# A change to a kernel

A Trainium2 kernel in Tile. Each change is traced through the code before it is run; then its result is given, and at the end why.

## The inputs

From the reference program:

~~~python
D_MODEL = 2048
BATCH = 1
SEQ = 512
DEPTH = 1
PLE_DIM = 256
HEAD_DIM = 128
ATTN_HEADS = 8
RET_HEADS = 8
ATTN_WIDTH = ATTN_HEADS * HEAD_DIM
RET_WIDTH = RET_HEADS * HEAD_DIM
MIX_WIDTH = ATTN_WIDTH + RET_WIDTH
IN_COLS = 3 * ATTN_WIDTH + 4 * RET_WIDTH
D_FF = -(-(8 * D_MODEL) // (3 * 256)) * 256
MOBA_BLOCK = 256
MOBA_TOPK = 3
MOBA_Q_CHUNK = 32
RET_CHUNK = 128
ROPE_THETA = 10000.0
RMS_EPS = 1e-6
NEG_INF = -1e30
kernel_name = "hymba_moba_retnet_hybrid_layer"
_drawn_inputs = setup_inputs
def setup_inputs(seed: int = 0) -> dict:
    key = jax.random.key(seed)
    ks = jax.random.split(key, 20)
    f32 = jnp.float32
    nrm = lambda k, shape, fan: jax.random.normal(k, shape, f32) * (fan ** -0.5)
    gain = lambda k, shape: 1.0 + 0.05 * jax.random.normal(k, shape, f32)
    return {
        "x": jax.random.normal(ks[0], (BATCH, SEQ, D_MODEL), f32),
        "p": jax.random.normal(ks[1], (DEPTH, BATCH, SEQ, PLE_DIM), f32),
        "g_mix": gain(ks[2], (DEPTH, D_MODEL)),
        "w_in": nrm(ks[3], (DEPTH, D_MODEL, IN_COLS), D_MODEL),
        "q_norm": gain(ks[4], (DEPTH, HEAD_DIM)),
        "k_norm": gain(ks[5], (DEPTH, HEAD_DIM)),
        "g_ret": gain(ks[6], (DEPTH, RET_WIDTH)),
        "w_o": nrm(ks[7], (DEPTH, MIX_WIDTH, D_MODEL), MIX_WIDTH),
        "g_ffn": gain(ks[8], (DEPTH, D_MODEL)),
        "w_gate": nrm(ks[9], (DEPTH, D_MODEL, D_FF), D_MODEL),
        "w_up": nrm(ks[10], (DEPTH, D_MODEL, D_FF), D_MODEL),
        "w_down": nrm(ks[11], (DEPTH, D_FF, D_MODEL), D_FF),
        "g_ple": gain(ks[12], (DEPTH, D_MODEL)),
        "w_ple_gate": nrm(ks[13], (DEPTH, D_MODEL, D_MODEL), D_MODEL),
        "b_ple_gate": 0.01 * jax.random.normal(ks[14], (DEPTH, D_MODEL), f32),
        "w_ple_proj": nrm(ks[15], (DEPTH, PLE_DIM, D_MODEL), PLE_DIM),
    }
def setup_inputs(seed=0):
    import zlib
    import numpy as np
    out = dict(_drawn_inputs(seed))
    spreads = {}
    factors = {'q_norm': 8.0, 'k_norm': 8.0, 'g_ret': 2.746, 'g_ple': 23.881, 'b_ple_gate': 200.0}
    for name, (base, spread) in spreads.items():
        noise = np.random.default_rng([zlib.crc32(name.encode()), seed]).standard_normal(out[name].shape)
        drawn = base * np.exp(spread * noise) if base else spread * noise
        out[name] = __import__('jax').numpy.asarray(drawn.astype(out[name].dtype))
    for name, factor in factors.items():
        out[name] = (out[name] * factor).astype(out[name].dtype)
    return out
~~~

## The kernel

This version passes the check below. Parts that the changes do not touch are left out, as marked.

~~~python
import math
from contextlib import ExitStack
import numpy as np
import concourse.bass as bass
import concourse.tile as tile
from concourse import mybir
from concourse._compat import with_exitstack
F32 = mybir.dt.float32
F32R = mybir.dt.float32r
BF16 = mybir.dt.bfloat16
AF = mybir.ActivationFunctionType
ALU = mybir.AluOpType
AX = mybir.AxisListType
P = 128
T = 512
D = 2048
NB = T // P
NC = D // P
NS = D // 512
HD = 128
NPAIR = 4
DFF = 5632
FS = DFF // 512
EPS = 1e-6
NEG = -1e30
SCALE = 1.0 / math.sqrt(HD)
@with_exitstack
def layer_kernel(ctx, tc, x, xT, pT, g_mix, wqk, w_vg, qk_norm, g_ret, w_ow, g_ffn,
                 w_gu, w_dn, g_ple, w_pl, b_pg, w_pp,
                 ident_c, rope_c, ropeT_c, decay_c, mask_c, out):
    nc = tc.nc
    PSUM = bass.MemoryType.PSUM
    def pool(name, bufs=1, side="left", **kw):
        return tc.tile_pool(name=name, bufs=bufs, side=side, reuse_waits="tile", **kw)
    consts = ctx.enter_context(tc.tile_pool(name="consts", bufs=1))
    stat = ctx.enter_context(tc.tile_pool(name="stat", bufs=4))
    rawq = ctx.enter_context(tc.tile_pool(name="rawq", bufs=4))
    wq = ctx.enter_context(tc.tile_pool(name="wq", bufs=3))
    tp_p = ctx.enter_context(tc.tile_pool(name="tp_p", bufs=2, space=PSUM))
    dram = ctx.enter_context(tc.tile_pool(name="dram", bufs=1, space=bass.MemoryType.DRAM))
    def split(H, L, src, scale=None):
        if scale is None:
            nc.scalar.activation(H, src, AF.Copy)
            nc.vector.tensor_tensor(L, src, H.bitcast(F32), op=ALU.subtract)
        else:
# ... lines 46 to 55 stand in the diff
        nc.vector.tensor_tensor(o, a, b, op=ALU.add)
    def power(dst, src, n):
        nc.gpsimd.tensor_tensor(dst, src, neghalf[:, :1].to_broadcast([P, n]), op=ALU.pow)
    def rstd_of(ssq, r):
        nc.vector.tensor_reduce(r, ssq, axis=AX.X, op=ALU.add)
        nc.vector.tensor_scalar(r, r, 1.0 / D, EPS, op0=ALU.mult, op1=ALU.add)
        power(r, r, NB)
# ... lines 63 to 69 stand in the diff
    gm = consts.tile([P, NC], F32)
    gf = consts.tile([P, NC], F32)
    gp = consts.tile([P, NC], F32)
    gr = consts.tile([P, 8], F32)
    nc.vector.memset(neghalf, -0.5)
    nc.scalar.dma_start(gm, g_mix)
    ssq = [stat.tile([P, NB, NS], F32, name=f"ssq{i}", bufs=1) for i in range(3)]
    rstd = [stat.tile([P, NB], F32, name=f"rstd{i}", bufs=1) for i in range(3)]
    ORDER = ["1", "5", "6", "3", "7", "2", "4"]
    def kept(name, n):
        return {p: dram.tile([P, n + 2 if p == "4" and n == 4 else n, 2, 256], F32R, name=f"{name}_{p}")
                for p in ORDER}
    KG = [8, 8, 6]
    s_mix = kept("mix", 8)
    s_h2 = kept("h2", 4)
    s_a = [kept(f"a{i}", n) for i, n in enumerate(KG)]
    s_h3 = kept("h3", 4)
    xd = [[dram.tile([P, NS, T], F32, name=f"x{i}_{b}") for b in range(NB)] for i in range(4)]
    ppd = [dram.tile([P, NS, T], F32, name=f"pp_{b}") for b in range(NB)]
    vd = [dram.tile([P, NB, 2, 1024], F32R, name=f"v_{i}") for i in range(2)]
    sgd = dram.tile([P, NB, 1024], F32, name="sg")
    BANK = {"1": "X", "5": "Z", "6": "Y", "3": "Z", "7": "Y", "2": "X", "4": "Y"}
# ... lines 92 to 97 left out
    pools = {}
    def later(n, fn):
        due.setdefault(now[0] + n, []).append(fn)
    def run(before=lambda i: None):
        i = -3
        while i < len(steps) or due:
            now[0] = i
            before(i)
            for n, act in ((2, "extract"), (3, "add"), (0, "multiply")):
                if 0 <= i + n < len(steps):
                    g, p, u = steps[i + n]
                    getattr(g, act)(p, u)
            for fn in due.pop(i, []):
                fn()
            i += 1
        steps.clear()
    def ev_tile(tag, bufs=2, shape=(P, T), name=None, dt=F32):
        return pools["ev"].tile(list(shape), dt, name=name or tag, tag=tag, bufs=bufs)
    def factors(a0, a1, sink):
        lo, hi = slice(0, 256), slice(256, 512)
        t = [ev_tile("t", 2, (P, 2, 256)) for _ in range(2)]
        s1, s2, s3, s4 = t[0][:, 0], t[0][:, 1], t[1][:, 0], t[1][:, 1]
        made = {"1": a0[:, lo], "5": s1, "6": s2, "3": s4, "7": s3, "2": a1[:, lo], "4": a1[:, hi]}
        first = {"5": lambda: sub(s1, a0[:, hi], a1[:, hi]), "6": lambda: sub(s2, a0[:, lo], s1),
                 "3": lambda: sub(s4, a1[:, lo], s2), "7": lambda: sub(s3, a1[:, hi], s2)}
        for p in ORDER:
            if p in first:
                first[p]()
            H, L, end = sink(p)
# ... lines 127 to 136 left out
    def factor_tile(p):
        return pools.get("s" + p, pools["s"]).tile(
            [P, 8, 2, 256], F32R, name="s" + p, tag="s" + p)
# ... lines 140 to 146 left out
    class Group:
        def __init__(self, src, units, tiles, evac, order=None, after=lambda p: None, ready=lambda p, u: None):
# ... lines 149 to 154 left out
        def load(self, q, u):
            t = rawq.tile([P, 2, T], F32, name="raw", tag={"11": "l1", "12": "bd"}.get(q, "c"))
            nc.sync.dma_start(t, self.src(int(q[0]) - 1, int(q[1]) - 1, self.units[u]))
            self.raw[q, u] = t
        def load_next(self, q, u):
            if self.next is not None:
                n, m = len(self.units), len(self.next.units)
                for v in [u] + (list(range(n, m)) if u == n - 1 else []):
                    if v < m:
                        self.next.load(q, v)
        def add(self, p, u):
            r = lambda q: self.raw[q, u]
            if p == "5":
                plus(r("11"), r("11"), r("12"))
            elif p == "6":
                plus(r("11"), r("11"), r("22"))
            elif p == "7":
                plus(r("12"), r("12"), r("22"))
                self.load("21", u)
            elif p == "4":
                plus(r("11"), r("11"), r("21"))
                self.load_next("22", u)
        def extract(self, p, u):
            wh = wq.tile([P, 2, T], F32R, name="wh", tag="wh")
            wl = wq.tile([P, 2, T], F32R, name="wl", tag="wl")
            split(wh, wl, self.raw[SOURCE[p], u])
            self.w[p, u] = wh, wl
            if p == "4":
                self.load_next("11", u)
            elif p == "7":
                self.load_next("12", u)
            self.ready(p, u)
        def multiply(self, p, u):
            wh, wl = self.w.pop((p, u))
# ... lines 189 to 195 stand in the diff
            for b in range(2):
                at = slice(b * P, (b + 1) * P)
                for c in range(2):
                    s = self.tiles[p][:, 2 * u + c]
                    mm3(self.bank[k][b], s[:, 0, at], s[:, 1, at], wh[:, c, :], wl[:, c, :],
                        first and c == 0, last and c == 1, p in "237")
            if last:
                self.after(p)
                self.evac(self, p)
    def chained(groups):
        for a, b in zip(groups, groups[1:]):
            a.next = b
        for q in ("11", "12", "22"):
            for u in range(len(groups[0].units)):
                groups[0].load(q, u)
    def evacuate(finish, ahead=None):
        def evac(g, p):
            X, Y, Z = (g.bank.get(k) for k in "XYZ")
            quarter = QUARTER.get(p)
            early = [ahead(*quarter, b) if quarter and ahead else None for b in range(2)]
            def go():
                if p == "1":
                    g.e1 = [ev_tile("e1") for _ in range(2)]
                elif p == "5":
                    g.e5 = [ev_tile("e5") for _ in range(2)]
                elif p == "6":
                    g.v = [ev_tile("v") for _ in range(2)]
                for b in range(2):
                    if p == "1":
                        nc.scalar.activation(g.e1[b], X[b], AF.Copy)
                    elif p == "5":
                        nc.scalar.activation(g.e5[b], Z[b], AF.Copy)
                    elif p == "6":
                        sub(g.v[b], Y[b], g.e1[b])
                    elif p == "3":
                        plus(g.v[b], Z[b], g.v[b])
                        finish(*quarter, b, g.v[b], early[b])
                    elif p == "7":
                        sub(g.e1[b], Y[b], g.e1[b])
                        plus(g.e5[b], g.e5[b], g.e1[b])
                        finish(*quarter, b, g.e5[b], early[b])
                    elif p == "2":
                        finish(*quarter, b, X[b], early[b])
                    elif p == "4":
                        sub(g.e1[b], Y[b], g.e1[b])
                        finish(*quarter, b, g.e1[b], early[b])
            later(1 if p == "5" else 2, go)
        return evac
# ... lines 244 to 250 stand in the diff
        a1 = ev_tile("A")
        if gain is None:
            nc.scalar.activation(a1, tps[1], AF.Copy)
            factors(tps[0], a1, sink)
        else:
            a0 = ev_tile("A")
            nc.scalar.activation(a0, tps[0], AF.Copy, scale=gain(k0))
            nc.scalar.activation(a1, tps[1], AF.Copy, scale=gain(k0 + 1))
            factors(a0, a1, sink)
    def residual(n, i, units, old, new, turn):
        outs = {}
        def ahead(th, nh, b):
            t = ev_tile("g", 4, name="xin")
            nc.sync.dma_start(t, old(2 * th + b, 2 * n + nh))
            return t
        def finish(th, nh, b, part, t):
# ... lines 267 to 269 left out
            plus(o, part, t)
# ... lines 271 to 274 left out
            sq = ev_tile("A", name="sq")
            nc.scalar.activation(sq, o, AF.Square, accum_out=ssq[j][:, tb, s:s + 1])
            outs[tb, nh] = o
            if len([k for k in outs if k[1] == nh]) < NB:
                return
            for u in range(2):
# ... lines 281 to 285 left out
                wait = 1 + 2 * u if n == 0 else units - 2 + u if nh else 1 + u
# ... lines 287 to 293 left out
    h_ctx = ctx.enter_context(ExitStack())
# ... lines 295 to 311 left out
    idle = tp_p.tile([P, T], F32, name="tp", tag="tp")
    for _ in range(10):
        nc.tensor.matmul(idle, zeros[:, :P], zeros, start=True, stop=True)
    class Plain:
# ... lines 316 to 318 left out
        def load(self, u):
            self.raw[u] = rawq.tile([P, 2, T], F32, name="raw", tag="l1" if u < 4 else "c")
            nc.sync.dma_start(self.raw[u], wqk[0, u])
        def add(self, p, u):
            pass
        def extract(self, p, u):
            self.w[u] = [wq.tile([P, 2, T], F32R, name=n, tag=n) for n in ("wh", "wl")]
            split(*self.w[u], self.raw[u])
        def multiply(self, p, u):
            if u == 0:
                self.acc = [pools["chain"].tile([P, T], F32, name=k, tag=k) for k in ("Y0", "Y1", "Z0", "Z1")]
            wh, wl = self.w.pop(u)
            for b in range(NB):
                at = slice(b * P, (b + 1) * P)
# ... lines 333 to 337 left out
        def evac(self):
            for b in range(NB):
                t = ev_tile("o", 4, name="z0")
                nc.scalar.activation(t, self.acc[b], AF.Copy)
                nc.sync.dma_start(zd[b], t)
# ... lines 343 to 347 left out
        nc.scalar.activation(t, t, AF.Copy, scale=gm[:, k:k + 1])
        return t
    def first_factors(k):
# ... lines 351 to 353 left out
        s1, s2, s3, s4 = t[0][:, 0], t[0][:, 1], t[1][:, 0], t[1][:, 1]
# ... lines 355 to 362 left out
    def values(i):
        def finish(th, nh, b, part, _):
            tb = 2 * th + b
            H = ev_tile("o", 4, name="vH", dt=F32R)
            L = ev_tile("o", 4, name="vL", dt=F32R)
# ... lines 368 to 382 left out
    nc.sync.dma_start(ident, ident_c)
    nc.sync.dma_start(gf, g_ffn)
    nc.sync.dma_start(gp, g_ple)
    nc.sync.dma_start(gr, g_ret)
    def beside(i):
        if -2 <= i < NC // 2 - 2:
            for k in (2 * i + 4, 2 * i + 5):
                t = h_chunk(k)
                split(h[:, k, 0, :], h[:, k, 1, :], t)
            first.load(i + 2)
        if 2 <= i < 2 + NC // 2:
            first_factors(i - 2)
        for at, q in ((2, "11"), (3, "12"), (6, "22")):
            if i == at:
                for u in range(4):
                    groups[0].load(q, u)
        if 7 <= i < 23:
            b, s = divmod(i - 7, NS)
            t = ev_tile("o", 4, name="xn")
            nc.sync.dma_start(t, x[b * P:(b + 1) * P, s * T:(s + 1) * T])
            sq = ev_tile("o", 4, name="sq")
            nc.scalar.activation(sq, t, AF.Square, accum_out=ssq[0][:, b, s:s + 1])
        elif i == 23:
            rstd_of(ssq[0], rstd[0])
    run(beside)
    s_ctx.close()
    ev_ctx.close()
    chain_ctx.close()
# ... lines 411 to 456 stand in the diff
    nc.sync.dma_start(tab[0], rope_c)
    nc.sync.dma_start(mask, mask_c)
    nc.sync.dma_start(gain, bass.AP(tensor=qk_norm.tensor, offset=qk_norm.offset,
                                    ap=[[0, P], [HD, 2], [1, HD]]))
    rstd1 = rstd[0]
    rstd1sq = stat.tile([P, NB], F32, name="rstd1sq", bufs=1)
    nc.vector.tensor_tensor(rstd1sq, rstd1, rstd1, op=ALU.mult)
    def load_ropeT():
        t = ap.tile([P, 2, T], F32, name="ropeT", tag="rope")
        nc.sync.dma_start(t, ropeT_c)
        bc = rp_tile("bc")
        nc.scalar.activation(bc, over_partitions(rstd1), AF.Copy)
        nc.vector.tensor_tensor(t, t, bc[:, None, :].to_broadcast([P, 2, T]), op=ALU.mult)
        tab[0] = t
    def qk_pair():
        H = ap.tile([P, T], F32R, name="qkH", tag="qkH", bufs=4)
        L = ap.tile([P, T], F32R, name="qkL", tag="qkL", bufs=4)
        return H, L
    def v_of(i):
        v = ap.tile([P, NB, 2, 256], F32R, name="v", tag="v")
        j = i % NPAIR
        for b in range(NB):
            nc.sync.dma_start(v[:, b].bitcast(F32), vd[i // NPAIR][:, b, :, j * 256:(j + 1) * 256].bitcast(F32))
        return v
    def p_tiles():
        PH = ap.tile([P, 1664], F32R, name="PH", tag="PH")
        PL = ap.tile([P, 1664], F32R, name="PL", tag="PL")
        return PH, PL
    def weighted(v, ps, j):
        PH, PL = ps
        hd = slice(j * HD, (j + 1) * HD)
        o = at_p.tile([P, T], F32, name="at", tag="at")
        for kb in range(NB):
            q0 = min(kb, 2) * P
            at = slice(384 * kb + q0, 384 * kb + T)
            mm3(o[:, q0:], v[:, kb, 0, hd], v[:, kb, 1, hd], PH[:, at], PL[:, at], kb == 0, kb == NB - 1)
        return o
    def qk_attn(i):
        made = []
        def evac(b, acc):
            z = rp_tile("z", (P, 2, 2, HD))
            a4 = acc.rearrange("p (s h d) -> p s h d", s=2, h=2)
            nc.vector.tensor_tensor(z, a4, gain[:, :, None, :].to_broadcast([P, 2, 2, HD]), op=ALU.mult)
            ms = stat.tile([P, 4], F32, name="ms")
            m = rm_tile("m", (P, 4, 2, HD // 2))
            for j in range(4):
                nc.scalar.activation(m[:, j].rearrange("p u e -> p (u e)"), acc[:, j * HD:(j + 1) * HD],
                                     AF.Square, accum_out=ms[:, j:j + 1])
            nc.vector.tensor_scalar(ms, ms, rstd1sq[:, b:b + 1], 1.0 / HD, op0=ALU.mult, op1=ALU.mult)
            nc.vector.tensor_scalar(ms, ms, EPS, None, op0=ALU.add)
            rs = stat.tile([P, 4], F32, name="rs")
            power(rs, ms, 4)
            nc.vector.tensor_scalar(rs, rs, rstd1[:, b:b + 1], None, op0=ALU.mult)
            z3 = z.rearrange("p s h d -> p (s h) d")
            zh = z.rearrange("p s h (u e) -> p (s h) u e", u=2)
            sn = tab[0][:, 1, b, :].rearrange("p (u e) -> p u e", u=2)
            for u in range(2):
                nc.gpsimd.tensor_tensor(m[:, :, u, :], zh[:, :, 1 - u, :],
                                        sn[:, u:u + 1, :].to_broadcast([P, 4, HD // 2]), op=ALU.mult)
            nc.vector.tensor_tensor(z3, z3, tab[0][:, 0, b:b + 1, :].to_broadcast([P, 4, HD]), op=ALU.mult)
            nc.vector.tensor_tensor(z3, z3, m.rearrange("p f u e -> p f (u e)"), op=ALU.add)
            nc.vector.tensor_tensor(z3, z3, rs[:, :, None].to_broadcast([P, 4, HD]), op=ALU.mult)
            made.append(z)
        if i == 0:
            for b in range(NB):
                t = rm_tile("z0")
# ... lines 523 to 567 stand in the diff
            z = rm_tile("zr")
            nc.scalar.activation(z, acc, AF.Copy)
            m = rm_tile("mr")
            half = HD // 2
            nc.scalar.dma_start(m[:half], z[half:])
            nc.scalar.dma_start(m[half:], z[:half])
            cs, sn = tab[0][:, 0, :], tab[0][:, 1, :]
            nc.vector.tensor_tensor(z, z, cs, op=ALU.mult)
            nc.vector.tensor_tensor(m, m, sn, op=ALU.mult)
            nc.vector.tensor_tensor(z, z, m, op=ALU.add)
# ... lines 578 to 656 stand in the diff
        nc.sync.dma_start(raw, pT[k * P:(k + 1) * P, :])
        both = ap.tile([P, 2, T], F32R, name="pT", tag="rope" if k == 0 else "pT")
# ... lines 659 to 683 stand in the diff
    groups = []
    for n in range(2):
        groups.append(Group(lambda kh, nh, u, n=n: w_ow[n, kh, nh, u], range(4), s_o,
                            residual(n, 0, 4, lambda tb, s: x[tb * P:(tb + 1) * P, s * T:(s + 1) * T],
                                     lambda tb, s: xd[0][tb][:, s], (1, gf, s_h2, s_c)),
                            None if n else in_units(((0, 1, 2), (3,))),
                            reload(s_c, s_h2, 4, turning) if n else lambda p: None))
    def swiglu(j):
        kg = min(j // 4, 2)
        act = {}
        def finish(th, nh, b, part, _):
# ... lines 695 to 699 left out
            s = ev_tile("g", 4) if th == 0 else part
            nc.scalar.activation(s, part, AF.Silu, scale=r)
            a = act[tb]
            nc.vector.scalar_tensor_tensor(a, a, r, s, op0=ALU.mult, op1=ALU.mult)
# ... lines 704 to 708 left out
    for j in range(FS):
        groups.append(Group(lambda kh, nh, u, j=j: w_gu[j, kh, nh, u], range(4), s_c, swiglu(j),
# ... lines 711 to 713 left out
    for kg in range(3):
        for n in range(2):
# ... lines 716 to 718 left out
            groups.append(Group(lambda kh, nh, u, n=n: w_dn[n, kh, nh, u], range(first[kg], first[kg + 1]), s_d[kg],
# ... lines 720 to 723 left out
    def load_bias():
        for s in range(NS):
            t = ev_tile("o", 4, name="bias")
            nc.sync.dma_start(t, bass.AP(tensor=b_pg.tensor, offset=b_pg.offset + s * T, ap=[[0, P], [1, T]]))
            bias_t.append(t)
    def gate(n):
        def ahead(th, nh, b):
            tb, s = 2 * th + b, 2 * n + nh
            t = [ev_tile("g", 4, name="xin"), ev_tile("g", 4, name="pp")]
# ... lines 733 to 735 left out
        def finish(th, nh, b, part, t):
            tb, s = 2 * th + b, 2 * n + nh
            o = ev_tile("A", name="y") if (th, nh) == (0, 0) else part
            nc.vector.scalar_tensor_tensor(o, part, rstd[2][:, tb:tb + 1], bias_t[s], op0=ALU.mult, op1=ALU.add)
            nc.scalar.activation(o, o, AF.Sigmoid)
            nc.vector.tensor_tensor(o, o, t[1], op=ALU.mult)
            plus(o, o, t[0])
            nc.sync.dma_start(out[tb * P:(tb + 1) * P, s * T:(s + 1) * T], o)
        return evacuate(finish, ahead)
    for n in range(2):
        groups.append(Group(lambda kh, nh, u, n=n: w_pl[n, kh, nh, u], range(4), s_e, gate(n),
# ... lines 747 to 753 stand in the diff
    inv_r = np.power(np.float32(10000.0), -np.linspace(0.0, 1.0, HD // 2, dtype=np.float32))
    rope = []
    for inv in (inv_a, inv_r):
        ang = (pos[:, None] * inv.astype(np.float32)[None, :]).astype(np.float64)
        c, s = np.cos(ang), np.sin(ang)
        rope.append(np.stack([np.concatenate([c, c], 1), np.concatenate([-s, s], 1)], 0))
    rel = np.arange(-P, T)[None, :] - np.arange(P)[:, None]
    g = 1.0 - 2.0 ** (-5.0 - np.arange(8))
    decay = np.where(rel[None] >= 0, g[:, None, None] ** np.maximum(rel, 0)[None], 0.0) * HD ** -0.5
    m = np.where(np.arange(P)[None, :] <= np.arange(P)[:, None], 0.0, NEG)
    f = lambda a: np.ascontiguousarray(a, dtype=np.float32)
    return {"ident_c": f(np.eye(P)),
            "rope_c": f(rope[0].reshape(2, NB, P, HD).transpose(2, 0, 1, 3)),
            "ropeT_c": f(rope[1].transpose(2, 0, 1)),
            "decay_c": f(decay), "mask_c": f(m)}
# ... lines 769 to 774 left out
def _layout(x, p, g_mix, w_in, q_norm, k_norm, g_ret, w_o, g_ffn, w_gate, w_up,
# ... lines 776 to 779 left out
    both = lambda a, b: c(np.concatenate([a.reshape(D, NPAIR, 256), b.reshape(D, NPAIR, 256)], 2)).reshape(D, -1)
# ... lines 781 to 794 left out
def kernel(**inputs):
# ... lines 796 to 799 left out
    args, feeds = {}, {}
    for name, a in arrays.items():
        feeds[f"in_{name}"] = a
        args[name] = nc.dram_tensor(f"in_{name}", a.shape, mybir.dt.from_np(a.dtype), kind="ExternalInput").ap()
# ... lines 804 to 808 left out
~~~

## The check

Each version is built for the chip and then run in the instruction-level simulator with its race detector on. The run must end, and the outputs must be finite and agree with the reference within bounds. A version can fail by a data race, a semaphore race, a deadlock, NaN or inf, wrong values, a read of memory that it has not written, or a refusal by the build. The simulator fills memory that was never written with NaN and refuses most reads of bytes that still belong to an earlier tile. Tile gives a tile its slot at its first write; tiles of one tag take their slots in the order in which the code first writes them, while other ready work may be reordered; a deadlock over slots is found when the kernel is built.

## Change 1, to the kernel above

~~~diff
--- before.py
+++ after.py
@@ -46,10 +46,19 @@
             nc.scalar.activation(H, src, AF.Copy, scale=scale)
             nc.vector.scalar_tensor_tensor(L, src, scale, H.bitcast(F32),
                                            op0=ALU.mult, op1=ALU.subtract)
+    in_order = [False]
+    def matmul(*args, **kw):
+        ins = nc.tensor.matmul(*args, **kw)
+        if in_order[0]:
+            tc.keep_in_program_order(ins)
+    def transpose(o, a):
+        ins = nc.tensor.transpose(o, a, ident)
+        if in_order[0]:
+            tc.keep_in_program_order(ins)
     def mm3(o, aH, aL, bH, bL, start, stop, goes_on=False):
-        nc.tensor.matmul(o, aH, bH, start=start, stop=False, skip_group_check=goes_on)
-        nc.tensor.matmul(o, aH, bL, start=False, stop=False, skip_group_check=goes_on)
-        nc.tensor.matmul(o, aL, bH, start=False, stop=stop, skip_group_check=goes_on)
+        matmul(o, aH, bH, start=start, stop=False, skip_group_check=goes_on)
+        matmul(o, aH, bL, start=False, stop=False, skip_group_check=goes_on)
+        matmul(o, aL, bH, start=False, stop=stop, skip_group_check=goes_on)
     def sub(o, a, b):
         nc.vector.tensor_tensor(o, a, b, op=ALU.subtract)
     def plus(o, a, b):
@@ -63,7 +72,7 @@
     def over_partitions(r):
         tp = tp_p.tile([P, T], F32, name="tp", tag="tp")
         for b in range(NB):
-            nc.tensor.transpose(tp[:, b * P:(b + 1) * P], r[:, b:b + 1].to_broadcast([P, P]), ident)
+            transpose(tp[:, b * P:(b + 1) * P], r[:, b:b + 1].to_broadcast([P, P]))
         return tp
     ident = consts.tile([P, P], F32)
     neghalf = consts.tile([P, 1], F32)
@@ -189,7 +198,7 @@
             k = BANK[p]
             first = p in OPENS and self.left[p] == len(self.units)
             if first:
-                self.bank[k] = [pools["chain"].tile([P, T], F32, name=k + str(b), tag=k + str(b))
+                self.bank[k] = [pools.get("chain" + k, pools["chain"]).tile([P, T], F32, name=k + str(b), tag=k + str(b))
                                 for b in range(2)]
             self.left[p] -= 1
             last = self.left[p] == 0
@@ -244,7 +253,7 @@
     def chunk_of(get, k):
         tp = tp_p.tile([P, T], F32, name="tp", tag="tp")
         for b in range(NB):
-            nc.tensor.transpose(tp[:, b * P:(b + 1) * P], get(b)[:, k * P:(k + 1) * P], ident)
+            transpose(tp[:, b * P:(b + 1) * P], get(b)[:, k * P:(k + 1) * P])
         return tp
     def to_factors(get, k0, sink, gain=None):
         tps = [chunk_of(get, k) for k in (k0, k0 + 1)]
@@ -411,46 +420,53 @@
     mix_ctx = ctx.enter_context(ExitStack())
     ap = mix_ctx.enter_context(pool("ap", side="right"))
     pools["ev"] = ev2 = mix_ctx.enter_context(pool("ev_mix", side="right"))
-    acc_p = mix_ctx.enter_context(pool("acc_p", 4, space=PSUM))
-    at_p = mix_ctx.enter_context(pool("at_p", 2, space=PSUM))
+    acc_ctx = ctx.enter_context(ExitStack())
+    acc_p = acc_ctx.enter_context(pool("acc_p", 4, space=PSUM))
+    at_ctx = ctx.enter_context(ExitStack())
+    at_p = at_ctx.enter_context(pool("at_p", 2, space=PSUM, side="right"))
+    in_order[0] = True
+    slot = [0]
+    pieces = {}
+    def at_slot(n, fn):
+        pieces.setdefault(slot[0] + n, []).append(fn)
+    def tick():
+        slot[0] += 1
+        for fn in pieces.pop(slot[0], []):
+            fn()
     def rp_tile(name, shape=(P, T)):
         return ev2.tile(list(shape), F32, name=name, tag="rp", bufs=4)
     def rm_tile(name, shape=(P, T), dt=F32):
         return ev2.tile(list(shape), dt, name=name, tag="rm", bufs=4)
     hT = [(h[:, k, 0, :], h[:, k, 1, :]) for k in range(NC)]
     tags = ["l1", "bd", "c"]
-    def weights(src):
-        tags.append(tags.pop(0))
-        raw = rawq.tile([P, 2, T], F32, name="raw", tag=tags[0])
-        wh = wq.tile([P, 2, T], F32R, name="wh", tag="wh")
-        wl = wq.tile([P, 2, T], F32R, name="wl", tag="wl")
-        nc.sync.dma_start(raw, src)
-        split(wh, wl, raw)
-        return wh, wl
-    def rows(units, evac):
-        accs = [acc_p.tile([P, T], F32, name="acc", tag="acc") for _ in range(NB)]
-        for u, src in enumerate(units):
-            wh, wl = weights(src)
-            for b in range(NB):
-                at = slice(b * P, (b + 1) * P)
-                for c in range(2):
-                    k = 2 * u + c
-                    H, L = hT[k]
-                    mm3(accs[b], H[:, at], L[:, at], wh[:, c, :], wl[:, c, :], k == 0, k == NC - 1)
-        for b in range(NB):
-            evac(b, accs[b])
-    def cols(units, evac):
+    stream = [wqk[i, u] for i in range(1, 2 * NPAIR) for u in range(NC // 2)] + [w_pp[n] for n in range(NS)]
+    ready = []
+    def weights():
+        while stream and len(ready) < 3:
+            tags.append(tags.pop(0))
+            raw = rawq.tile([P, 2, T], F32, name="raw", tag=tags[0])
+            wh = wq.tile([P, 2, T], F32R, name="wh", tag="wh")
+            wl = wq.tile([P, 2, T], F32R, name="wl", tag="wl")
+            nc.sync.dma_start(raw, stream.pop(0))
+            split(wh, wl, raw)
+            ready.append((wh, wl))
+        return ready.pop(0)
+    def projection(rows):
         accs = [acc_p.tile([P, T], F32, name="acc", tag="acc") for _ in range(4)]
-        for u, src in enumerate(units):
-            wh, wl = weights(src)
+        for u in range(NC // 2):
+            wh, wl = weights()
             for f in range(4):
+                if f % 2 == 0:
+                    tick()
                 at = slice(f * P, (f + 1) * P)
                 for c in range(2):
                     k = 2 * u + c
                     H, L = hT[k]
-                    mm3(accs[f], wh[:, c, at], wl[:, c, at], H, L, k == 0, k == NC - 1)
-        for f in range(4):
-            evac(f, accs[f])
+                    if rows:
+                        mm3(accs[f], H[:, at], L[:, at], wh[:, c, :], wl[:, c, :], k == 0, k == NC - 1)
+                    else:
+                        mm3(accs[f], wh[:, c, at], wl[:, c, at], H, L, k == 0, k == NC - 1)
+        return accs
     tab = [ap.tile([P, 2, NB, HD], F32, name="rope", tag="rope")]
     sides = ap.tile([P, 3, P], F32, name="sides", tag="dec")
     mask, gain = sides[:, 0, :], sides[:, 1:, :]
@@ -523,45 +539,56 @@
                 nc.sync.dma_start(t, zd[b])
                 evac(b, t)
         else:
-            rows([wqk[i, u] for u in range(NC // 2)], evac)
+            for b, acc in enumerate(projection(True)):
+                evac(b, acc)
         return made
     def attend(z, v, j):
-        got = []
-        for s in range(2):
-            tp = tp_p.tile([P, T], F32, name="tp", tag="tp")
-            for b in range(NB):
-                nc.tensor.transpose(tp[:, b * P:(b + 1) * P], z[b][:, s, j, :], ident)
-            H, L = qk_pair()
-            split(H, L, tp)
-            got += [H, L]
-        qH, qL, kH, kL = got
-        PH, PL = p_tiles()
-        nc.vector.tensor_scalar(PH[:, 1408:1536], ident, 0.0, None, op0=ALU.mult)
-        nc.vector.tensor_scalar(PL[:, 1408:1536], ident, 0.0, None, op0=ALU.mult)
-        for qb in range(NB):
-            nk = (qb + 1) * P
-            q = slice(qb * P, nk)
-            n = max(nk, 256)
-            s = at_p.tile([P, T], F32, name="at", tag="at")
-            mm3(s[:, :n], qH[:, q], qL[:, q], kH[:, :n], kL[:, :n], True, True)
-            nc.vector.tensor_tensor(s[:, q], s[:, q], mask, op=ALU.add)
-            mx = stat.tile([P, 1], F32, name="mx")
-            nc.vector.tensor_reduce(mx, s[:, :nk], axis=AX.X, op=ALU.max, negate=True)
-            nc.vector.tensor_scalar(mx, mx, SCALE, None, op0=ALU.mult)
-            pt = ap.tile([P, T], F32, name="pt", tag="pt", bufs=2)
-            sm = stat.tile([P, 1], F32, name="sm")
-            nc.scalar.activation(pt[:, :nk], s[:, :nk], AF.Exp, bias=mx, scale=SCALE, accum_out=sm)
-            nc.vector.reciprocal(sm, sm)
-            nc.vector.tensor_scalar(pt[:, :nk], pt[:, :nk], sm, None, op0=ALU.mult)
-            tp = tp_p.tile([P, T], F32, name="tp", tag="tp")
-            for kb in range(qb + 1):
-                nc.tensor.transpose(tp[:, kb * P:(kb + 1) * P], pt[:, kb * P:(kb + 1) * P], ident)
-            blocks = lambda t: t.rearrange("p (k c) -> p k c", c=P)[:, qb:4 * qb + 1:3, :]
-            split(blocks(PH), blocks(PL), tp[:, :nk].rearrange("p (k c) -> p k c", c=P))
-        o = weighted(v, (PH, PL), j)
-        a = ev_tile("A", name="o")
-        nc.scalar.activation(a, o, AF.Copy)
-        return a
+        got, pts, ps = [], {}, []
+        def turned():
+            for s in range(2):
+                tp = tp_p.tile([P, T], F32, name="tp", tag="tp")
+                for b in range(NB):
+                    transpose(tp[:, b * P:(b + 1) * P], z[b][:, s, j, :])
+                H, L = qk_pair()
+                split(H, L, tp)
+                got.extend([H, L])
+        def scores(qbs):
+            qH, qL, kH, kL = got
+            for qb in qbs:
+                nk = (qb + 1) * P
+                q = slice(qb * P, nk)
+                n = max(nk, 256)
+                s = at_p.tile([P, T], F32, name="at", tag="at")
+                mm3(s[:, :n], qH[:, q], qL[:, q], kH[:, :n], kL[:, :n], True, True)
+                nc.vector.tensor_tensor(s[:, q], s[:, q], mask, op=ALU.add)
+                mx = stat.tile([P, 1], F32, name="mx")
+                nc.vector.tensor_reduce(mx, s[:, :nk], axis=AX.X, op=ALU.max, negate=True)
+                nc.vector.tensor_scalar(mx, mx, SCALE, None, op0=ALU.mult)
+                pt = ap.tile([P, T], F32, name="pt", tag="pt", bufs=2)
+                sm = stat.tile([P, 1], F32, name="sm")
+                nc.scalar.activation(pt[:, :nk], s[:, :nk], AF.Exp, bias=mx, scale=SCALE, accum_out=sm)
+                nc.vector.reciprocal(sm, sm)
+                nc.vector.tensor_scalar(pt[:, :nk], pt[:, :nk], sm, None, op0=ALU.mult)
+                pts[qb] = pt
+        def weights_turned(qbs):
+            if not ps:
+                ps.extend(p_tiles())
+                for t in ps:
+                    nc.vector.tensor_scalar(t[:, 1408:1536], ident, 0.0, None, op0=ALU.mult)
+            PH, PL = ps
+            for qb in qbs:
+                nk = (qb + 1) * P
+                tp = tp_p.tile([P, T], F32, name="tp", tag="tp")
+                for kb in range(qb + 1):
+                    transpose(tp[:, kb * P:(kb + 1) * P], pts[qb][:, kb * P:(kb + 1) * P])
+                blocks = lambda t: t.rearrange("p (k c) -> p k c", c=P)[:, qb:4 * qb + 1:3, :]
+                split(blocks(PH), blocks(PL), tp[:, :nk].rearrange("p (k c) -> p k c", c=P))
+        def result():
+            o = weighted(v, ps, j)
+            a = ev_tile("A", name="o")
+            nc.scalar.activation(a, o, AF.Copy)
+            return a
+        return turned, scores, weights_turned, result
     def qk_ret(i):
         made = []
         def evac(f, acc):
@@ -578,79 +605,98 @@
             H, L = qk_pair()
             split(H, L, z)
             made.append((H, L))
-        cols([wqk[i, u] for u in range(NC // 2)], evac)
+        for f, acc in enumerate(projection(False)):
+            evac(f, acc)
         return made
     def retain(qk, v, j, h):
         (qH, qL), (kH, kL) = qk[j], qk[2 + j]
-        dec = ap.tile([P, P + T], F32, name="dec", tag="dec")
-        nc.sync.dma_start(dec, decay_c[h])
-        sg = rp_tile("sg", (P, NB, HD))
-        nc.sync.dma_start(sg, sgd[:, :, h * HD:(h + 1) * HD])
-        PH, PL = p_tiles()
-        for kb in range(NB):
-            q0 = min(kb, 2) * P
-            n = T - q0
-            d0 = P - (kb * P - q0)
-            s = at_p.tile([P, T], F32, name="at", tag="at")
-            k = slice(kb * P, (kb + 1) * P)
-            mm3(s[:, :n], kH[:, k], kL[:, k], qH[:, q0:], qL[:, q0:], True, True)
-            pf = ap.tile([P, T], F32, name="pt", tag="pt", bufs=2)
-            nc.vector.tensor_tensor(pf[:, :n], s[:, :n], dec[:, d0:d0 + n], op=ALU.mult)
-            at = slice(384 * kb + q0, 384 * kb + T)
-            split(PH[:, at], PL[:, at], pf[:, :n])
-        hd = slice(j * HD, (j + 1) * HD)
-        r = rp_tile("r", (P, NB, HD))
-        ms = stat.tile([P, NB], F32, name="ms")
-        for half in range(2):
-            o = at_p.tile([P, 2, 2, HD], F32, name="at", tag="at")
-            for qb in (2 * half, 2 * half + 1):
-                for kb in range(qb + 1):
-                    at = slice(384 * kb + qb * P, 384 * kb + (qb + 1) * P)
-                    nc.tensor.matmul(o[:, qb % 2], PH[:, at], v[:, kb, :, hd], start=kb == 0, stop=False)
-                    nc.tensor.matmul(o[:, qb % 2], PL[:, at], v[:, kb, :, hd], start=False, stop=kb == qb)
-            both = slice(2 * half, 2 * half + 2)
-            nc.scalar.activation(r[:, both], o[:, :, 0], AF.Copy)
-            plus(r[:, both], r[:, both], o[:, :, 1])
-        sq = ap.tile([P, T], F32, name="pt", tag="pt", bufs=2)
-        for qb in range(NB):
-            nc.scalar.activation(sq[:, qb * P:(qb + 1) * P], r[:, qb], AF.Square, accum_out=ms[:, qb:qb + 1])
-        nc.vector.tensor_scalar(ms, ms, 1.0 / HD, EPS, op0=ALU.mult, op1=ALU.add)
-        rs = stat.tile([P, NB], F32, name="rs")
-        power(rs, ms, NB)
-        for qb in range(NB):
-            nc.vector.scalar_tensor_tensor(r[:, qb], r[:, qb], rs[:, qb:qb + 1], sg[:, qb],
-                                           op0=ALU.mult, op1=ALU.mult)
-        tp = tp_p.tile([P, T], F32, name="tp", tag="tp")
-        for qb in range(NB):
-            nc.tensor.transpose(tp[:, qb * P:(qb + 1) * P], r[:, qb], ident)
-        a = ev_tile("A", name="r")
-        nc.scalar.activation(a, tp, AF.Copy, scale=gr[:, h:h + 1])
-        return a
+        own = {}
+        def load():
+            own["dec"] = ap.tile([P, P + T], F32, name="dec", tag="dec")
+            nc.sync.dma_start(own["dec"], decay_c[h])
+            own["sg"] = rp_tile("sg", (P, NB, HD))
+            nc.sync.dma_start(own["sg"], sgd[:, :, h * HD:(h + 1) * HD])
+        def scores(kbs):
+            if 0 in kbs:
+                own["p"] = p_tiles()
+            PH, PL = own["p"]
+            for kb in kbs:
+                q0 = min(kb, 2) * P
+                n = T - q0
+                d0 = P - (kb * P - q0)
+                s = at_p.tile([P, T], F32, name="at", tag="at")
+                k = slice(kb * P, (kb + 1) * P)
+                mm3(s[:, :n], kH[:, k], kL[:, k], qH[:, q0:], qL[:, q0:], True, True)
+                pf = ap.tile([P, T], F32, name="pt", tag="pt", bufs=2)
+                nc.vector.tensor_tensor(pf[:, :n], s[:, :n], own["dec"][:, d0:d0 + n], op=ALU.mult)
+                at = slice(384 * kb + q0, 384 * kb + T)
+                split(PH[:, at], PL[:, at], pf[:, :n])
+        def normed():
+            hd = slice(j * HD, (j + 1) * HD)
+            PH, PL = own["p"]
+            r = own["r"] = rp_tile("r", (P, NB, HD))
+            ms = stat.tile([P, NB], F32, name="ms")
+            for half in range(2):
+                o = at_p.tile([P, 2, 2, HD], F32, name="at", tag="at")
+                for qb in (2 * half, 2 * half + 1):
+                    for kb in range(qb + 1):
+                        at = slice(384 * kb + qb * P, 384 * kb + (qb + 1) * P)
+                        matmul(o[:, qb % 2], PH[:, at], v[:, kb, :, hd], start=kb == 0, stop=False)
+                        matmul(o[:, qb % 2], PL[:, at], v[:, kb, :, hd], start=False, stop=kb == qb)
+                both = slice(2 * half, 2 * half + 2)
+                nc.scalar.activation(r[:, both], o[:, :, 0], AF.Copy)
+                plus(r[:, both], r[:, both], o[:, :, 1])
+            sq = ap.tile([P, T], F32, name="pt", tag="pt", bufs=2)
+            for qb in range(NB):
+                nc.scalar.activation(sq[:, qb * P:(qb + 1) * P], r[:, qb], AF.Square, accum_out=ms[:, qb:qb + 1])
+            nc.vector.tensor_scalar(ms, ms, 1.0 / HD, EPS, op0=ALU.mult, op1=ALU.add)
+            rs = stat.tile([P, NB], F32, name="rs")
+            power(rs, ms, NB)
+            for qb in range(NB):
+                nc.vector.scalar_tensor_tensor(r[:, qb], r[:, qb], rs[:, qb:qb + 1], own["sg"][:, qb],
+                                               op0=ALU.mult, op1=ALU.mult)
+        def result():
+            tp = tp_p.tile([P, T], F32, name="tp", tag="tp")
+            for qb in range(NB):
+                transpose(tp[:, qb * P:(qb + 1) * P], own["r"][:, qb])
+            a = ev_tile("A", name="r")
+            nc.scalar.activation(a, tp, AF.Copy, scale=gr[:, h:h + 1])
+            return a
+        return load, scores, normed, result
     def back(p, pairs):
         nc.scalar.dma_start(s_o[p][:, pairs].bitcast(F32), s_mix[p][:, pairs].bitcast(F32))
-    qk, v = qk_attn(0), v_of(0)
     s_o = {}
     def mixed(i, made):
         spilled = spill(s_mix, i, 0)
         direct = into(s_o, i)
         factors(*made, lambda p: (direct if p in s_o else spilled)(p))
+    def heads(i, made, v):
+        out = []
+        if i < NPAIR:
+            (turn0, scores0, weights0, result0), (turn1, scores1, weights1, result1) = \
+                [attend(made, v, j) for j in range(2)]
+            plan = ((7, turn0), (8, lambda: scores0((0, 1))), (10, lambda: weights0((0, 1))),
+                    (10, lambda: scores0((2, 3))), (11, turn1), (12, lambda: weights0((2, 3))),
+                    (12, lambda: scores1((0, 1))), (14, lambda: out.append(result0())),
+                    (14, lambda: weights1((0, 1))), (14, lambda: scores1((2, 3))),
+                    (16, lambda: weights1((2, 3))), (18, lambda: out.append(result1())))
+        else:
+            (load0, scores0, normed0, result0), (load1, scores1, normed1, result1) = \
+                [retain(made, v, j, 2 * (i - NPAIR) + j) for j in range(2)]
+            plan = ((1, load0), (5, lambda: scores0((0, 1))), (6, lambda: scores0((2, 3))), (6, load1),
+                    (8, normed0), (9, lambda: scores1((0, 1))), (10, lambda: scores1((2, 3))),
+                    (11, lambda: out.append(result0())), (12, normed1), (15, lambda: out.append(result1())))
+        for n, fn in plan:
+            at_slot(n, fn)
+        at_slot(plan[-1][0], lambda: mixed(i, out))
     for i in range(2 * NPAIR):
-        if i < NPAIR:
-            made = [attend(qk, v, j) for j in range(2)]
-        else:
-            made = [retain(qk, v, j, 2 * (i - NPAIR) + j) for j in range(2)]
-        if i + 2 != 2 * NPAIR:
-            mixed(i, made)
-        if i + 1 < 2 * NPAIR:
-            if i + 1 == NPAIR:
-                load_ropeT()
-            qk = qk_attn(i + 1) if i + 1 < NPAIR else qk_ret(i + 1)
-            v = v_of(i + 1)
-        if i + 2 == 2 * NPAIR:
-            h_ctx.close()
-            pools["s"] = ctx.enter_context(pool("s2"))
-            s_o.update({p: factor_tile(p) for p in "1563"})
-            mixed(i, made)
+        if i == NPAIR:
+            load_ropeT()
+        qk = qk_attn(i) if i < NPAIR else qk_ret(i)
+        heads(i, qk, v_of(i))
+    h_ctx.close()
+    pools["s"] = ctx.enter_context(pool("s2"))
+    s_o.update({p: factor_tile(p) for p in "1563"})
     pTH = []
     for k in range(2):
         raw = rm_tile("praw")
@@ -659,25 +705,38 @@
         pTH.append([both[:, 0], both[:, 1]])
         split(*pTH[k], raw)
     for n in range(NS):
-        wh, wl = weights(w_pp[n])
+        wh, wl = weights()
         accs = [acc_p.tile([P, T], F32, name="acc", tag="acc") for _ in range(NB)]
         for b in range(NB):
+            if b % 2 == 0:
+                tick()
             at = slice(b * P, (b + 1) * P)
             for c in range(2):
                 mm3(accs[b], pTH[c][0][:, at], pTH[c][1][:, at], wh[:, c, :], wl[:, c, :], c == 0, c == 1)
             t = rm_tile("pp")
             nc.scalar.activation(t, accs[b], AF.Copy)
             nc.sync.dma_start(ppd[b][:, n], t)
-        for p in "156" if n < 3 else "3":
-            back(p, slice(2 * n, 2 * n + 2) if n < 3 else slice(0, 6))
-    mix_ctx.close()
-    later_s = ctx.enter_context(pool("s3"))
-    pools.update({"s" + p: later_s for p in "724"})
-    pools["ev"] = ctx.enter_context(pool("ev3", side="right"))
+        for p in "156":
+            back(p, slice(2 * n, 2 * n + 2 if n < 3 else 7))
+    back("3", slice(0, 7))
+    acc_ctx.close()
     pools["chain"] = ctx.enter_context(pool("chain2", space=PSUM))
-    s_o.update({p: factor_tile(p) for p in "724"})
-    for p in "724":
-        nc.sync.dma_start(s_o[p].bitcast(F32), s_mix[p].bitcast(F32))
+    def take_over(i):
+        if 0 <= i < 10:
+            tick()
+        if i == 5:
+            at_ctx.close()
+            pools["chainY"] = ctx.enter_context(pool("chain3", space=PSUM, side="right"))
+        if i == 8:
+            assert not pieces
+            in_order[0] = False
+            mix_ctx.close()
+            later_s = ctx.enter_context(pool("s3"))
+            pools.update({"s" + p: later_s for p in "724"})
+            pools["ev"] = ctx.enter_context(pool("ev3", side="right"))
+            s_o.update({p: factor_tile(p) for p in "724"})
+            for p in "724":
+                nc.sync.dma_start(s_o[p].bitcast(F32), s_mix[p].bitcast(F32))
     s_c, s_e = {}, {}
     s_d = [{}, {}, {}]
     turning = {"1": 4, "5": 1}
@@ -747,7 +806,11 @@
                             None if n else in_units(((0, 1), (3,), (2,)))))
     chained(groups)
     b_at = steps.index((groups[-2], "3", 0))
-    run(lambda i: load_bias() if i == b_at else None)
+    def before(i):
+        take_over(i)
+        if i == b_at:
+            load_bias()
+    run(before)
 def _constants():
     pos = np.arange(T, dtype=np.float32)
     inv_a = np.power(np.float32(10000.0), -np.arange(0, HD, 2, dtype=np.float32) / np.float32(HD))
~~~

### Trace

1. Hunks in order.
- `matmul`/`transpose` wrappers pass PE instructions to `tc.keep_in_program_order` while `in_order[0]` is set; `mm3`, `over_partitions` and `chunk_of` use them.
- `Group.multiply` may take bank Y from pool `chainY`.
- `acc_p` and `at_p` get their own stacks, `at_p` on the right; `slot`, `pieces`, `tick` appear.
- `weights()` draws from one `stream` with lookahead; `rows`/`cols` become `projection`.
- `attend` and `retain` become closures; `heads` places them at slots (tags rp, pt, PH, PL, qkH, qkL, at, tp, dec, v, A).
- All pairs are queued through `heads`; `s2` opens after the loop.
- The w_pp loop ticks; `back` covers pairs 0 to 6; `take_over` swaps pools inside `run`.

2. Slot numbers. `projection` ticks at f=0 and f=2 of 8 units: 16 ticks. Pair 0 has no projection, so `heads(i)` runs at slot 16i; `heads(7)` runs at 112. The w_pp loop ticks at b=0 and b=2 for four n, reaching 120. `take_over` ticks at i=0..9, giving 121 at i=0 and 129 at i=8. The last piece of pair 7 is 112+15=127, at i=6. `assert not pieces` at i=8 holds, since every slot is visited once.

3. Weight stream. It has 7·8 + 4 = 60 entries; `weights()` is called 56 + 4 = 60 times. The first call fills wh/wl three deep, exactly bufs=3. Call 2 adds the fourth, written after the matmuls of the first. Middle call 30: two are ready, one is added and takes the slot whose matmuls precede it. Last call: the stream is empty and `ready` holds one. `ready.pop(0)` keeps load order, so the last four are w_pp[0..3]. No slot waits on a later reader.

4. Attention, pair 1 (base 16), with PE held in order. Does any PE instruction need a slot that only a later PE instruction frees?
- pt (2): scores0 at 24 takes two; weights0((0,1)) at 26 reads them before scores0((2,3)) at 26; weights0((2,3)) at 28 precedes scores1((0,1)); weights1((0,1)) at 30 precedes scores1((2,3)); weights1((2,3)) at 32.
- PH/PL (1): first written at 26; pair 0's `result1` read its own at 18. Head 1's at 30 follows `result0` at 30.
- qkH/qkL (4): turn0 at 23 takes two and turn1 at 27 two; pair 0's last score read was at 14.
- A (2): results at 30 and 34, then `mixed` at 34, appended after `result1`.
All close on list order in `plan`.

5. Zeros and values. `for t in ps` zeroes 1408:1536 in both tiles for each head, before `weighted` reads 1408:1664 at kb=3. The split at qb=3 writes blocks 3, 6, 9, 12, the last ending at 1664. No unwritten column is read.

6. v has one buffer. `v_of(i)` is coded at 16i, while pair i−1's `result1` reads the old v at 16i+2. Cycle? The new DMA only waits; its first reader is `result0` at 16i+14 (attention) or `normed0` at 16i+8, both after 16i+2. PE reaches the old reads without the new v. No cycle.

7. `load_ropeT` at slot 48 is the tightest place. `bc` is the fifth rp tile while pair 3's four z tiles fill the tag; they are last read by turn1 at 59, coded later. The activation into `bc` must wait, so the `tp` of `over_partitions` stays occupied. Does PE stall? Its transposes need only one tp buffer, which frees from earlier work. Turn0 at 55, weights0 at 58 and turn1 at 59 then share the other tp buffer; each is released by its split, and no piece holds two tp tiles unread. Turn1 frees z, `bc` is written, `t` is multiplied, and its first reader is `qk_ret(4)` after slot 64. This is no cycle with slots taken from a free pool, as the scheduler does; a strictly rotating ring would close one, since turn0's second tp would want the held buffer. The residual risk sits here.

8. Retention, pair 4 (base 64). `sides` shares tag dec: mask is last read at 62 and gain in `qk_attn(3)`; load0 writes dec at 65. scores0 reads it at 69 and 70, load1 takes the slot at 70 after that, scores1 reads at 73 and 74; pair 5's load0 is at 81. rp holds sg0 (65), sg1 (70), r0 (72), r1 (76): four, r1 freed at 79. qkH from `qk_ret(4)` waits for pair 3's scores at 62, already coded; pair 5's come at 80, after 74. PH at 69 follows `result1` of pair 3 at 66; at 73 it follows `normed0` at 72. Closed.

9. The spilled pairs. Pair 6 finishes at 96+15=111, before `s_o` is filled, so all seven products go to `s_mix`. `back` copies 0:2, 2:4, 4:6, 6:7 for "156" and 0:7 for "3". Pair 7's `mixed` at i=6 finds "1563" in `s_o` and writes index 7 directly, while "724" are spilled; at i=8 the whole `s_mix` of "724" is read, all eight entries written. Does a multiply read index 7 too early? Unit 3 uses indices 6 and 7. The body of `in_units` is left out, so the position of unit 3 is not fixed by printed lines. The argument `((0,1,2),(3,))` is consistent with nine steps of "1", "5", "6" before unit 3 at i=9: banks X, Z, Y open at 0, 3, 6, and product 3 cannot add onto Z until 5 is complete.

10. PSUM banks. tp 2 + acc 4 + at 2 = 8. After `acc_ctx.close()` chain2 holds X0, X1, Z0, Z1, four banks; `chain3` puts Y0, Y1 in the two right-hand banks. The last at user is `normed1` at 124, i=3; close is at i=5; Y is first written at i=6 under the order of step 9. `result1` at 127 uses tp_p. Eight banks, no overlap. The PSUM page's warning that `first_mm` clears a whole bank is respected: each X, Y, Z tile owns its bank. Retention's `o` keeps its sequential groups in one bank.

11. SBUF. `h` is last read by `projection(7)`, before `h_ctx.close()`. `s2` adds four tiles of 16 KiB while ap and ev_mix live, as it did earlier. s3 and ev3 open only after `mix_ctx.close()` at i=8; `mixed(7)` at i=6 used the old ev. The first Group evacuation comes after "1" completes at i=9, two steps later, so it takes ev3. `pT` for k=0 takes tag rope after `qk_ret(7)` read it.

12. Names and operands. Closures in `heads` bind i, made, v and out as locals; `in_order` falls to False at i=8. No operand changes engine or memory, and semaphores stay Tile's.

13. Weighing. Every reordered slot has its last reader coded early enough, or a waiter nobody earlier needs. The riskiest new access is `bc` in `load_ropeT` behind pair 3's z; `(11, turn1)` closes it, running at 59 before the rotary reads after 64. A slot deadlock there is the main alternative, followed by the unseen order in `in_units`. The forecast is a pass.

Verdict before the run: it passes the check (chance of passing: 75 in 100).

### Result

The version passed the check.

## Why change 1 passed

A near version read memory that it had not written, or went out of bounds:

~~~text
RuntimeError: Attempt to read data for sbuf tensor s1_6360 (id: 1013) accessed memory that's potentially conflicting with
  - h_154 (line 305, id: 18)
~~~

From that version to this one:

~~~diff
--- before.py
+++ after.py
@@ -717,6 +717,7 @@
             nc.scalar.activation(t, accs[b], AF.Copy)
             nc.sync.dma_start(ppd[b][:, n], t)
-        for p in "156" if n < 3 else "3":
-            back(p, slice(2 * n, 2 * n + 2) if n < 3 else slice(0, 6))
+        for p in "156":
+            back(p, slice(2 * n, 2 * n + 2 if n < 3 else 7))
+    back("3", slice(0, 7))
     acc_ctx.close()
     pools["chain"] = ctx.enter_context(pool("chain2", space=PSUM))
~~~

The weakest place is the copy of pair 6's mixed factors. The change queues every pair through `heads`: pair 6's `mixed` comes at slot 96 + 15 = 111, in the w_pp loop's predecessor `projection(7)`, while `s_o` is still empty, so its products are spilled. `s_o.update({p: factor_tile(p) for p in "1563"})` comes after the loop; only pair 7, at slot 127, writes these four directly.

So index 6 of s1, s5, s6 and s3 must be copied back. `back(p, slice(2 * n, 2 * n + 2 if n < 3 else 7))` covers 0:2, 2:4, 4:6 and 6:7, and `back("3", slice(0, 7))` covers 0:7.

The near version stopped at index 5 for all four. The message fits: the read of `s1_6360` met bytes still belonging to `h_154`, because `s2` opens after `h_ctx.close()` and likely takes over h's space. The index is not in the message; index 6 is the only one the differing lines leave out for "1".

The old kernel was safe with 0:6, since `if i + 2 == 2 * NPAIR:` delayed pair 6's `mixed` until `s_o` existed. The rule, from the code and the message: each index of a factor tile needs a direct write or a copy before `multiply` reads it.

On a chip. No chip run of this version is shown, and a pass in the simulator leaves that open.

The trace in hindsight. Step 9 decided it: it put pair 6 at 111 and recounted the copies as 6:7 for "156" and 0:7 for "3". Step 13 named `bc` as the riskiest access instead, but the reload was closed.

Step 6 is false for pairs 5 to 7: "pair i−1's `result1` reads the old v at 16i+2". There the earlier pair is retention, its `result1` falls at 16i−1 and reads no v; the last reader is `normed1` at 16i−4. The conclusion stands.

The pass settles step 7's doubt over a slot deadlock at `bc` for this build, and that the order in `in_units`, a guess in steps 9, 10 and 11 from left-out lines, leads to no fault the check sees.

To carry over. When a change delays a producer or moves it before the direct destination exists, recount which indices go through the spill and check that the copy back covers each one, the last included.
